# A change to a kernel

A Trainium2 kernel in Tile for eight cores. Each change is traced through the code before it is run; then its result is given, and at the end why.

## The inputs

From the reference program:

~~~python
D_MODEL = 1024
BATCH = 1
SEQ = 1024
DEPTH = 1
D_MIX = D_MODEL
GDN_HEADS = 4
GDN_DK = 128
GDN_DV = 128
MLSTM_HEADS = 4
MLSTM_DK = 128
MLSTM_DV = 128
N_DIR = 2
CONV_K = 5
CHUNK = 64
PEER_HEADS = 8
PEER_NKEYS = 128
PEER_N = PEER_NKEYS * PEER_NKEYS
PEER_DKEY = 256
PEER_TOPK = 16
PEER_BLOCK = 128
EPS = 1e-6
GDN_QK = GDN_HEADS * GDN_DK
GDN_V = GDN_HEADS * GDN_DV
ML_QK = MLSTM_HEADS * MLSTM_DK
ML_V = MLSTM_HEADS * MLSTM_DV
SPLIT_SIZES = (GDN_QK, GDN_QK, GDN_V, GDN_V, N_DIR * GDN_HEADS, N_DIR * GDN_HEADS,
               ML_QK, ML_QK, ML_V, ML_V, N_DIR * MLSTM_HEADS, N_DIR * MLSTM_HEADS)
D_IN = sum(SPLIT_SIZES)
kernel_name = "hybrid_gdn_mlstm_peer_block"
_drawn_inputs = setup_float32
def setup_float32(seed: int = 0) -> dict:
    key = jax.random.key(0)
    ks = jax.random.split(key, 20)
    f32 = jnp.float32
    nrm = lambda k, shp, sc: jax.random.normal(k, shp, f32) * sc
    dt = jnp.exp(jax.random.uniform(ks[5], (DEPTH, N_DIR, GDN_HEADS), f32,
                                    np.log(1e-3).astype(np.float32), np.log(1e-1).astype(np.float32)))
    return {
        "x": nrm(ks[0], (BATCH, SEQ, D_MODEL), 1.0),
        "norm1_g": 1.0 + nrm(ks[1], (DEPTH, D_MODEL), 0.02),
        "w_in": nrm(ks[2], (DEPTH, D_MODEL, D_IN), D_MODEL ** -0.5),
        "conv_w": nrm(ks[3], (DEPTH, 2 * GDN_QK + GDN_V, CONV_K), CONV_K ** -0.5),
        "gdn_a_log": jnp.log(jax.random.uniform(ks[4], (DEPTH, N_DIR, GDN_HEADS), f32, 1.0, 16.0)),
        "gdn_dt_bias": jnp.log(jnp.expm1(dt)),
        "gdn_norm_g": 1.0 + nrm(ks[6], (DEPTH, GDN_DV), 0.02),
        "mlstm_i_bias": nrm(ks[7], (DEPTH, N_DIR, MLSTM_HEADS), 0.1),
        "mlstm_f_bias": jax.random.uniform(ks[8], (DEPTH, N_DIR, MLSTM_HEADS), f32, 3.0, 6.0),
        "mlstm_norm_g": 1.0 + nrm(ks[9], (DEPTH, ML_V), 0.02),
        "w_out": nrm(ks[10], (DEPTH, D_MIX, D_MODEL), D_MIX ** -0.5),
        "norm2_g": 1.0 + nrm(ks[11], (DEPTH, D_MODEL), 0.02),
        "peer_wq": nrm(ks[12], (DEPTH, D_MODEL, PEER_HEADS * PEER_DKEY), D_MODEL ** -0.5),
        "peer_keys": nrm(ks[13], (DEPTH, PEER_HEADS, 2, PEER_NKEYS, PEER_DKEY // 2), (PEER_DKEY // 2) ** -0.5),
        "peer_u": nrm(ks[14], (DEPTH, PEER_N, D_MODEL), D_MODEL ** -0.5),
        "peer_v": nrm(ks[15], (DEPTH, PEER_N, D_MODEL), PEER_HEADS ** -0.5),
        "normf_g": 1.0 + nrm(ks[16], (D_MODEL,), 0.02),
    }
def setup_float32(seed=0):
    import zlib
    import numpy as np
    out = dict(_drawn_inputs(seed))
    spreads = {}
    factors = {'gdn_norm_g': 35.623,
     'mlstm_i_bias': 7.752,
     'mlstm_norm_g': 41.871,
     'normf_g': 23.404,
     'norm2_g': 16.866}
    for name, (base, spread) in spreads.items():
        noise = np.random.default_rng([zlib.crc32(name.encode()), seed]).standard_normal(out[name].shape)
        drawn = base * np.exp(spread * noise) if base else spread * noise
        out[name] = __import__('jax').numpy.asarray(drawn.astype(out[name].dtype))
    for name, factor in factors.items():
        out[name] = (out[name] * factor).astype(out[name].dtype)
    return out
def setup_inputs():
    return {k: jnp.asarray(v).astype(jnp.bfloat16) for k, v in setup_float32(0).items()}
~~~

## The kernel

This version passes the check below. Parts that the changes do not touch are left out, as marked.

~~~python
import numpy as np
import concourse.bass as bass
import concourse.tile as tile
from concourse import mybir
from concourse.kernels.custom_comms.mesh import tile_mesh_allgather_device, tile_mesh_alltoall_device
dt = mybir.dt
F32, F16, BF, I32 = dt.float32, dt.float16, dt.bfloat16, dt.int32
ALU = mybir.AluOpType
ACT = mybir.ActivationFunctionType
AX = mybir.AxisListType
GROUPS = [list(range(8))]
ALL = ("core_a", "core_b", "hbm")
EPS = 1e-6
DBG = None
def input_shard_spec():
    return {"peer_u": (None, ALL, None), "peer_v": (None, ALL, None)}
def _consts():
    i = np.arange(128)
    ident = np.eye(128)
    bd = lambda s: (i[:, None] // s == i[None, :] // s) * 1.0
    c16 = np.concatenate(
        [
# ... lines 23 to 30 left out
            np.tile(i[None, :], (128, 1)),
# ... lines 32 to 48 left out
    ci = np.concatenate([np.tile(i[None, :], (128, 1)), np.tile(np.array(codes)[None, :], (128, 1))], 1).astype(np.int32)
    return c16, c32, perm, core, ci
def kernel(tc, ins, outs):
    nc = tc.nc
    T, V, S, G, Y = nc.tensor, nc.vector, nc.scalar, nc.gpsimd, nc.sync
# ... lines 54 to 61 left out
    dd = pid % 2
    def bc(ap, n):
        return ap.unsqueeze(2).to_broadcast([ap.shape[0], ap.shape[1], n])
    def bcm(ap, n):
        return ap.unsqueeze(1).to_broadcast([ap.shape[0], n, ap.shape[1]])
    v8 = lambda ap: ap.rearrange("p (a b) -> p a b", a=8)
    def dbg(name, ap):
        if DBG is not None:
            DBG(nc, name, ap)
    win = ins["w_in"][0].rearrange("(k p) c -> p k c", p=128)
    x = ins["x"][0]
    cpool = tc.alloc_tile_pool(name="cst", bufs=1)
    c16 = cpool.tile([128, c16n.shape[1]], F16, name="c16")
    c32 = cpool.tile([128, 384], F32, name="c32")
    perm = cpool.tile([128, 128], F16, name="perm")
    core = cpool.tile([128, 16], F32, name="core")
    ci = cpool.tile([128, 178], I32, name="ci")
    id16, J16, m_bd, m_o16, m_o32, m_o64, m_sl, m_iu, iota = (c16[:, 128 * n : 128 * n + 128] for n in range(9))
    id32, tri32, one32 = (c32[:, 128 * n : 128 * n + 128] for n in range(3))
    eps = cpool.tile([128, 1], F32, name="eps")
    V.memset(eps[:], EPS)
    onesb = cpool.tile([128, 128], BF, name="onesb")
    V.memset(onesb[:], 1.0)
    rs16 = cpool.tile([128, 1], F32, name="rs16")
    ln16 = cpool.tile([128, 1], F32, name="ln16")
    V.memset(ln16[:], float(np.log(16.0)))
    lnq = cpool.tile([128, 1], F32, name="lnq")
    V.memset(lnq[:], float(-0.5 * np.log(128.0)))
    big = tc.alloc_tile_pool(name="big", bufs=1)
    UT = big.tile([128, 8, 2048], BF, name="UT")
    keysT = big.tile([128, 16, 128], BF, name="keysT", tag="kt")
    h2T = big.tile([128, 2, 8, 64], F16, name="h2T", tag="h2T")
    S.preload_act_table_set("natural_log_exp_and_others")
    pA = tc.alloc_tile_pool(name="pA", bufs=1)
    pw = tc.alloc_tile_pool(name="pw", bufs=2)
    dpool = tc.alloc_tile_pool(name="dram", bufs=1, space=bass.MemoryType.DRAM)
    ps = tc.alloc_tile_pool(name="ps", bufs=2, space=bass.MemoryType.PSUM)
    def P1():
        return ps.tile([128, 512], F32, tag="b1", name="b1", bufs=5)
    def P16():
        return ps.tile([128, 1024], F16, tag="b1", name="b1h", bufs=5)
    def Q1():
        return ps.tile([128, 512], F32, tag="bg", name="bg", bufs=3)
    def Q16():
        return ps.tile([128, 1024], F16, tag="bg", name="bgh", bufs=3)
    v4 = lambda ap: ap.rearrange("p (a b) -> p a b", a=4)
    HS = [slice(0, 512), slice(512, 1024)]
    Y.dma_start(out=perm[:], in_=permd[bass.ds(dd, 1), :, :].rearrange("a p f -> (a p) f"))
    xs = big.tile([128, 8, 1024], BF, name="xs", tag="hx")
    def ldx(j):
        Y.dma_start(out=xs[:, j, :], in_=x[bass.ds((dd * (7 - 2 * j) + j) * 128, 128), :])
    g1T = cpool.tile([128, 8], BF, name="g1T")
    OFF = [0, 512, 1024, 2064, 2576, 3088]
    Wraw = [pA.tile([128, 8, 128], BF, name=f"W{g}") for g in range(6)]
    Wg = [w[:].bitcast(F16) for w in Wraw]
    Wgt = pA.tile([128, 8, 32], BF, name="Wgt")
    Wvg = pA.tile([128, 8, 160], F16, name="Wvg")
    def ldw(g):
        Y.dma_start(out=Wraw[g][:], in_=win[:, :, bass.ds(hh * 128 + OFF[g], 128)])
    for j in range(4):
        ldx(j)
    S.dma_start(out=g1T[:], in_=ins["norm1_g"][0].rearrange("(k p) -> p k", p=128), allow_slow_non_contiguous=True)
    S.dma_start(out=core[:], in_=cored[bass.ds(pid, 1), :, :].rearrange("a p f -> (a p) f"))
# ... lines 125 to 133 left out
    cw = pA.tile([128, 3, 5], BF, name="cw")
    for g in range(3):
        Y.dma_start(out=cw[:, g, :], in_=ins["conv_w"][0][bass.ds(hh * 128 + 512 * g, 128), :])
    bia = pA.tile([128, 4, 8], BF, name="bia")
# ... lines 138 to 142 left out
    xo = pA.tile([128, 1024], BF, name="xo")
    Y.dma_start(out=xo[:], in_=x[bass.ds(pid * 128, 128), :])
    Wz8 = big.tile([128, 8, 512], BF, name="Wz0", tag="sc")
    Y.dma_start(out=Wz8[:], in_=win[:, :, 1536:2048])
    Wz9 = [pA.tile([128, 4, 512], BF, name=f"Wz1{hf}", tag=f"z{hf}") for hf in range(2)]
    for hf in range(2):
        Y.dma_start(out=Wz9[hf][:], in_=win[:, hf * 4 : hf * 4 + 4, 3600:4112])
    ngb = pA.tile([128, 640], BF, name="ngb")
# ... lines 151 to 156 left out
    ss = pA.tile([128, 9], F32, name="ss")
    rs = pA.tile([128, 9], F32, name="rs")
    def rsqrt(out, in_, scale, tmpname, bias=None):
        t = pw.tile(list(in_.shape), F32, name=tmpname, tag=tmpname)
        S.activation(t[:], in_, ACT.Ln, bias=eps[:], scale=scale)
        if bias is None:
            S.activation(out, t[:], ACT.Exp, scale=-0.5)
        else:
            S.activation(out, t[:], ACT.Exp, scale=-0.5, bias=bias)
    xTa = pA.tile([128, 8, 1024], F16, name="xT", tag="y")
    def xT(k, sl):
        return xTa[:, k, sl]
    G.tensor_tensor(Wvg[:, :, 128:160], Wgt[:], bc(g1T[:], 32), op=ALU.mult)
    G.tensor_tensor(Wvg[:, :, 0:128], Wraw[5][:], bc(g1T[:], 128), op=ALU.mult)
    va = pA.tile([128, 8, 129], F16, name="va")
    V.memset(va[:, :, 128:129], 1.0)
    gsl = pw.tile([128, 32, 8], F32, name="gsl", tag="dmn")
    for g in (1, 0, 2, 3, 4):
        G.tensor_tensor(Wg[g], Wraw[g][:], bc(g1T[:], 128), op=ALU.mult)
    for j in range(8):
        jk = pw.tile([128, 1024], BF, name="jk", tag="dif")
        xn = pw.tile([128, 1024], F16, name="xn", tag="xn")
# ... lines 179 to 184 left out
        pt = P16()
# ... lines 186 to 204 left out
    weff = pA.tile([128, 3, 5], F32, name="weff")
# ... lines 206 to 208 left out
    dg = pA.tile([128, 3, 5, 128], F16, name="dg", tag="dg")
    def taps(g):
        for tp in range(5):
            V.tensor_scalar(dg[:, g, tp, :], id16, weff[:, g, tp : tp + 1], None, op0=ALU.mult)
    def proj(P, g, n):
        p = P()
        for k in range(8):
            T.matmul(p[:], lhsT=Wg[g][:, k, :], rhs=xT(k, HS[n]), start=k == 0, stop=k == 7)
        return p
    pps, cvs = {}, {}
    def projpad(P, g, n):
        if n == 0:
            pps[g] = pA.tile([128, 1028], F16, name=f"pp{g}", tag=f"pp{g % 2}")
            G.memset(pps[g][:, 0:2], 0.0)
            G.memset(pps[g][:, 1026:1028], 0.0)
        p = proj(P, g, n)
        (V.tensor_copy if n and g == 1 else S.copy)(pps[g][:, 2 + n * 512 : 514 + n * 512], p[:])
    def convsilu(P, g, n):
        if n == 0:
            cvs[g] = pA.tile([128, 1024], F16, name=f"cv{g}")
        c, pp = cvs[g], pps[g]
        p = P()
        for tp in range(5):
            T.matmul(p[:], lhsT=dg[:, g, tp, :], rhs=pp[:, tp + n * 512 : tp + n * 512 + 512], start=tp == 0, stop=tp == 4)
        e = pw.tile([128, 512], F32, name="se", tag="se")
        S.activation(e[:], p[:], ACT.Exp, scale=-1.0)
        S.activation(e[:], e[:], ACT.Ln, bias=1.0)
        S.activation(e[:], e[:], ACT.Exp, scale=-1.0)
        V.tensor_tensor(c[:, HS[n]], p[:], e[:], op=ALU.mult)
    def l2n(P, g, n):
        hs, c = HS[n], cvs[g]
        sq = pw.tile([128, 512], BF, name="sq", tag="dif")
        V.tensor_tensor(sq[:], c[:, hs], c[:, hs], op=ALU.mult)
        rn = pw.tile([128, 512], F32, name="rn", tag="dmn")
        pn = P()
        T.matmul(pn[:], lhsT=onesb[:], rhs=sq[:], start=True, stop=True)
        S.activation(rn[:], pn[:], ACT.Ln, bias=eps[:])
        if g:
            S.activation(rn[:], rn[:], ACT.Exp, scale=-0.5)
        else:
            S.activation(rn[:], rn[:], ACT.Exp, scale=-0.5, bias=lnq[:])
        V.tensor_tensor(c[:, hs], c[:, hs], rn[:], op=ALU.mult)
    bsel = pA.tile([128, 4, 8], F32, name="bsel")
    V.tensor_tensor(bsel[:], bia[:], bcm(core[:, 2:10], 4), op=ALU.mult)
    b4 = pA.tile([128, 4], F32, name="b4")
    V.reduce_sum(b4[:], bsel[:], axis=AX.X)
    gx = pA.tile([128, 8, 4], F32, name="gx")
    V.reduce_sum(gx[:].rearrange("p a b -> p (a b)"), gsl[:], axis=AX.X)
    zg = pA.tile([128, 8, 4], F32, name="zg")
    V.tensor_scalar(zg[:, :, 0], gx[:, :, 0], b4[:, 1:2], None, op0=ALU.add)
# ... lines 259 to 261 left out
    sp = pA.tile([128, 8, 4], F32, name="sp")
# ... lines 263 to 266 left out
    ea = pA.tile([128, 1], F32, name="ea")
    S.activation(ea[:], b4[:, 0:1], ACT.Exp)
    gg = pA.tile([128, 8], F32, name="gg")
    V.tensor_scalar(gg[:], sp[:, :, 0], ea[:], -1.0, op0=ALU.mult, op1=ALU.mult)
    beta = pA.tile([128, 8], F32, name="beta")
    S.activation(beta[:], sp[:, :, 1], ACT.Exp, scale=-1.0)
    lf = pA.tile([128, 8], F32, name="lf")
    V.tensor_scalar(lf[:], sp[:, :, 3], -1.0, None, op0=ALU.mult)
    lnb = pA.tile([128, 8], F32, name="lnb")
    V.tensor_scalar(lnb[:], sp[:, :, 1], -1.0, None, op0=ALU.mult)
    nbeta = pA.tile([128, 8], F32, name="nbeta")
    V.tensor_scalar(nbeta[:], beta[:], -1.0, None, op0=ALU.mult)
    cs = pA.tile([128, 32], F32, name="cs")
    gcum, gl = cs[:, 0:8], cs[:, 8:16]
    Ebc = pA.tile([128, 1024], F16, name="Ebc")
    DT = pA.tile([128, 8, 128], F16, name="DT")
    Dm = pA.tile([128, 8, 128], F16, name="Dm")
    eg = pA.tile([128, 8], F32, name="eg")
    gt = pA.tile([128, 8], F32, name="gt")
    egl = pA.tile([128, 8], F32, name="egl")
    nbe = pA.tile([128, 8], F32, name="nbe")
    def cumul():
        pc = P1()
        T.matmul(pc[:, 0:8], lhsT=tri32, rhs=gg[:], start=True, stop=True)
        T.matmul(pc[:, 8:16], lhsT=one32, rhs=gg[:], start=True, stop=True)
        T.matmul(pc[:, 16:24], lhsT=tri32, rhs=lf[:], start=True, stop=True)
        T.matmul(pc[:, 24:32], lhsT=one32, rhs=lf[:], start=True, stop=True)
        V.tensor_copy(cs[:], pc[:, 0:32])
    def decay(n):
        h4 = slice(n * 4, n * 4 + 4)
        pgb = P1()
        for b in range(4):
            T.matmul(pgb[:, b * 128 : b * 128 + 128], lhsT=gg[:, n * 4 + b : n * 4 + b + 1].to_broadcast([128, 128]), rhs=tri32, start=True, stop=True)
        dif = pw.tile([128, 4, 128], F32, name="dif", tag="dif")
        V.tensor_tensor(dif[:], v4(pgb[:]), bc(gcum[:, h4], 128), op=ALU.subtract)
        dmn = pw.tile([128, 4, 128], F32, name="dmn", tag="dmn")
        V.tensor_scalar(dmn[:], dif[:], 0.0, None, op0=ALU.min)
        V.tensor_scalar(dif[:], dif[:], 0.0, None, op0=ALU.max)
        for b in range(4):
            S.activation(Dm[:, n * 4 + b, :], dif[:, b, :], ACT.Exp, scale=-1.0, bias=lnb[:, n * 4 + b : n * 4 + b + 1])
        V.tensor_tensor(Dm[:, h4, :], Dm[:, h4, :], bcm(m_sl, 4), op=ALU.mult)
        S.activation(Ebc[:, HS[n]], pgb[:], ACT.Exp)
        S.activation(DT[:, h4, :], dmn[:], ACT.Exp)
        G.tensor_tensor(DT[:, h4, :], DT[:, h4, :], bcm(m_iu, 4), op=ALU.mult)
    def colexp():
        S.activation(eg[:], gcum, ACT.Exp)
        S.activation(gt[:], gl, ACT.Exp)
        V.tensor_tensor(egl[:], gl, gcum, op=ALU.subtract)
        S.activation(egl[:], egl[:], ACT.Exp)
        V.tensor_tensor(nbe[:], nbeta[:], eg[:], op=ALU.mult)
    N = Dm
    QK = DT
    vb = pA.tile([128, 8, 128], F16, name="vb")
    kbe = pA.tile([128, 8, 128], F16, name="kbe")
    kd = pA.tile([128, 8, 128], F16, name="kd")
    ktv = pA.tile([128, 8, 128], F16, name="ktv")
    mq = pA.tile([128, 1024], F16, name="mq")
    mk = pA.tile([128, 1024], F16, name="mk")
    gz = pA.tile([128, 2, 4, 128], F16, name="gz")
    Y1 = pA.tile([128, 8, 256], F16, name="Y1")
    pre = pA.tile([128, 9], F32, name="pre")
    Fc = pA.tile([128, 8], F32, name="Fc")
    av = pA.tile([128, 8], F32, name="av")
    avr = pA.tile([8, 128], F32, name="avr")
    Mc = pA.tile([128, 8], F32, name="Mc")
    Mb = big.tile([128, 1024], F32, name="Mb", tag="x2")
    enm = pA.tile([128, 8], F32, name="enm")
    avd = dpool.tile([8, 128], F32, name="avd")
    Md = dpool.tile([8, 128], F32, name="Md")
    def runmax():
        V.memset(pre[:], 0.0)
        V.tensor_tensor_scan(pre[:, 1:9], cs[:, 24:32], cs[:, 24:32], 0.0, op0=ALU.add, op1=ALU.bypass)
        V.tensor_tensor(Fc[:], cs[:, 16:24], pre[:, 0:8], op=ALU.add)
        V.tensor_tensor(av[:], zg[:, :, 2], Fc[:], op=ALU.subtract)
        pa = P1()
        T.transpose(pa[0:8, 0:128], av[:], id32)
        V.tensor_copy(avr[:], pa[0:8, 0:128])
        S.dma_start(out=avd[:], in_=avr[:])
        S.dma_start(out=Mb[:], in_=avd[:].rearrange("a b -> (a b)").partition_broadcast(128))
    def runmax2():
        V.tensor_tensor_scan(Mb[:], Mb[:], Mb[:], 0.0, op0=ALU.max, op1=ALU.max)
        S.dma_start(out=Md[:].rearrange("a b -> (a b)").unsqueeze(0), in_=Mb[0:1, :])
        S.dma_start(out=Mc[:], in_=Md[:].rearrange("a b -> b a"), allow_slow_non_contiguous=True)
        V.tensor_tensor(enm[:], Fc[:], Mc[:], op=ALU.add)
        S.activation(enm[:], enm[:], ACT.Exp, scale=-1.0)
    Pm = [pA.tile([128, (8 - j) * 128], F16, name=f"Pm{j}") for j in range(8)]
    def decays(j0, n):
        for j in range(j0, j0 + n):
            w = (8 - j) * 128
            S.activation(Pm[j][:, 0:w], Mb[:, j * 128 :], ACT.Exp, scale=-1.0, bias=av[:, j : j + 1])
            G.affine_select(Pm[j][:, 0:128], Pm[j][:, 0:128], pattern=[[1, 128]], compare_op=ALU.is_ge, fill=0.0, base=0, channel_multiplier=-1)
    def qk(hf):
        kT, qT = cvs[1], cvs[0]
        pq = Q1()
        for b in range(4):
            sl = slice((hf * 4 + b) * 128, (hf * 4 + b) * 128 + 128)
            T.matmul(pq[:, b * 128 : b * 128 + 128], lhsT=kT[:, sl], rhs=qT[:, sl], start=True, stop=True)
        h4 = slice(hf * 4, hf * 4 + 4)
        V.tensor_tensor(QK[:, h4, :], v4(pq[:]), DT[:, h4, :], op=ALU.mult)
        G.tensor_tensor(qT[:, HS[hf]], qT[:, HS[hf]], Ebc[:, HS[hf]], op=ALU.mult)
    def ktok():
        ptk = Q16()
        for b in range(8):
            T.transpose(ptk[:, b * 128 : b * 128 + 128], cvs[1][:, b * 128 : b * 128 + 128], id16)
        S.copy(ktv[:], v8(ptk[:]))
        G.tensor_tensor(kbe[:], ktv[:], bc(nbe[:], 128), op=ALU.mult)
        G.tensor_tensor(kd[:], ktv[:], bc(egl[:], 128), op=ALU.mult)
    def vtok():
        ptv = Q16()
        for b in range(8):
            T.transpose(ptv[:, b * 128 : b * 128 + 128], cvs[2][:, b * 128 : b * 128 + 128], id16)
        S.copy(vb[:], v8(ptv[:]))
        G.tensor_tensor(vb[:], vb[:], bc(beta[:], 128), op=ALU.mult)
    def mproj(g, n):
        p = proj(Q1, g, n)
        if g == 3:
            S.copy(mq[:, HS[n]], p[:])
        else:
            S.mul(mk[:, HS[n]], p[:], 128.0**-0.5)
    hos = {}
    def own_h():
        jk = pw.tile([128, 1024], BF, name="jk", tag="dif")
        xon = pw.tile([128, 1024], F16, name="xn", tag="xn")
        S.activation(jk[:], xo[:], ACT.Square, accum_out=ss[:, 8:9])
        rsqrt(rs[:, 8:9], ss[:, 8:9], 1.0 / 1024, "rt1")
        V.tensor_scalar(xon[:], xo[:], rs[:, 8:9], None, op0=ALU.mult)
        hos["n"] = xon
    def own_t():
        xon = hos["n"]
        pt = Q16()
        for k in range(8):
            T.transpose(pt[:, k * 128 : k * 128 + 128], xon[:, k * 128 : k * 128 + 128], id16)
        hoT = pw.tile([128, 8, 128], F16, name="hoT", tag="xn")
        V.tensor_tensor(hoT[:], v8(pt[:]), bc(g1T[:], 128), op=ALU.mult)
        hos["t"] = hoT
    def bg_qv():
        taps(0)
        projpad(Q1, 0, 0)
        yield
        projpad(Q1, 0, 1)
        taps(2)
        yield
        convsilu(Q1, 0, 0)
        yield
        convsilu(Q1, 0, 1)
        yield
        projpad(Q1, 2, 0)
        yield
        projpad(Q1, 2, 1)
        yield
        l2n(Q1, 0, 0)
        yield
        l2n(Q1, 0, 1)
        yield
        ktok()
        yield
        convsilu(Q1, 2, 0)
        yield
        convsilu(Q1, 2, 1)
        yield
        qk(0)
# ... lines 428 to 446 left out
    def bg_ml():
# ... lines 448 to 452 left out
        def gzmm(n):
            p = Q1()
            for k in range(8):
                T.matmul(p[:], lhsT=hoT[:, k, :], rhs=Wz8[:, k, :] if n == 0 else Wz9[k // 4][:, k % 4, :], start=k == 0, stop=k == 7)
            t = pw.tile([128, 512], F32, name="gzt", tag="se")
            S.activation(t[:], p[:], ACT.Exp, scale=-1.0)
            S.activation(t[:], t[:], ACT.Ln, bias=1.0)
            S.activation(t[:], t[:], ACT.Exp, scale=-1.0)
            return p, t
        def gzev(n, p, t):
            gv = gz[:, n, :, :]
            if n == 0:
                V.tensor_tensor(t[:], p[:], t[:], op=ALU.mult)
                V.tensor_tensor(gv, v4(t[:]), bcm(ngb[:, 0:128], 4), op=ALU.mult)
            else:
                V.tensor_tensor(gv, v4(t[:]), v4(ngb[:, 128:640]), op=ALU.mult)
        def pmm(j):
            w = (8 - j) * 128
            r = []
            for c0 in range(0, w, 512):
                cw_ = min(512, w - c0)
                pq = Q1()
                T.matmul(pq[:, 0:cw_], lhsT=mk[:, j * 128 : j * 128 + 128], rhs=mq[:, j * 128 + c0 : j * 128 + c0 + cw_], start=True, stop=True)
                V.tensor_tensor(Pm[j][:, c0 : c0 + cw_], pq[:, 0:cw_], Pm[j][:, c0 : c0 + cw_], op=ALU.mult)
        def pvo(b):
            po = Q1()
            for j in range(b + 1):
                T.matmul(po[:, 0:129], lhsT=Pm[j][:, (b - j) * 128 : (b - j) * 128 + 128], rhs=va[:, j, :], start=j == 0, stop=j == b)
            dn = pw.tile([128, 1], F32, name="dn", tag="dn")
            V.tensor_scalar(dn[:], po[:, 128:129], -1.0, enm[:, b : b + 1], op0=ALU.mult, op1=ALU.max)
            V.tensor_tensor(dn[:], po[:, 128:129], dn[:], op=ALU.max)
            V.reciprocal(dn[:], dn[:])
            S.activation(Y1[:, bass.ds(dd * (7 - 2 * b) + b, 1), 128:256], po[:, 0:128].unsqueeze(1), ACT.Copy, scale=dn[:])
        pmm(0)
        yield
# ... lines 488 to 512 left out
        def __init__(self, *gens):
            self.q = [g() for g in gens]
        def fill(self, n=1):
            while n and self.q:
                try:
                    next(self.q[0])
                    n -= 1
                except StopIteration:
                    self.q.pop(0)
        def until(self, left):
            while len(self.q) > left:
                self.fill()
    bg = Bg(bg_qv, bg_ml)
    fill = bg.fill
    taps(1)
    projpad(P1, 1, 0)
    projpad(P1, 1, 1)
    fill()
    convsilu(P1, 1, 0)
    cumul()
    fill()
    convsilu(P1, 1, 1)
    l2n(P1, 1, 0)
    decay(0)
    fill()
    l2n(P1, 1, 1)
    decay(1)
    runmax()
    colexp()
    kT = cvs[1]
    NT = pA.tile([128, 8, 128], F16, name="NT")
    Tm, TT, Pa, PaT, Z = (pA.tile([128, 8, 128], F16, name=n) for n in ("Tm", "TT", "Pa", "PaT", "Z"))
    No = [pA.tile([128, 8, 128], F16, name=f"No{i}") for i in range(3)]
    for hf in range(2):
        h4 = slice(hf * 4, hf * 4 + 4)
        pk = P1()
        for b in range(4):
            sl = slice((hf * 4 + b) * 128, (hf * 4 + b) * 128 + 128)
            T.matmul(pk[:, b * 128 : b * 128 + 128], lhsT=kT[:, sl], rhs=kT[:, sl], start=True, stop=True)
        V.tensor_tensor(N[:, h4, :], v4(pk[:]), Dm[:, h4, :], op=ALU.mult)
        fill()
        ptn = P16()
        for b in range(4):
            T.transpose(ptn[:, b * 128 : b * 128 + 128], N[:, hf * 4 + b, :], id16)
        S.copy(NT[:, h4, :], v4(ptn[:, 0:512]))
        V.tensor_tensor(Pa[:, h4, :], N[:, h4, :], bcm(m_bd, 4), op=ALU.mult)
        V.tensor_tensor(PaT[:, h4, :], NT[:, h4, :], bcm(m_bd, 4), op=ALU.mult)
        V.tensor_tensor(Tm[:, h4, :], Pa[:, h4, :], bcm(id16, 4), op=ALU.add)
        V.tensor_tensor(TT[:, h4, :], PaT[:, h4, :], bcm(id16, 4), op=ALU.add)
        for i, m in enumerate([m_o16, m_o32, m_o64]):
            G.tensor_tensor(No[i][:, h4, :], NT[:, h4, :], bcm(m, 4), op=ALU.mult)
    def mm4(hf, lhs, rhs):
        p = P1()
        for b in range(4):
            T.matmul(p[:, b * 128 : b * 128 + 128], lhsT=lhs[:, hf * 4 + b, :], rhs=rhs[:, hf * 4 + b, :], start=True, stop=True)
        return v4(p[:])
    for lv in range(3):
        for hf in range(2):
            h4 = slice(hf * 4, hf * 4 + 4)
            a = mm4(hf, PaT, Pa)
            b_ = mm4(hf, Pa, PaT)
            S.copy(Pa[:, h4, :], a)
            S.copy(PaT[:, h4, :], b_)
            fill()
        for hf in range(2):
# ... lines 578 to 584 left out
    for lv in range(3):
        for hf in range(2):
            h4 = slice(hf * 4, hf * 4 + 4)
            a = mm4(hf, No[lv], Tm)
            (S.copy if hf else V.tensor_copy)(Z[:, h4, :], a)
        fill()
        for hf in range(2):
# ... lines 592 to 602 left out
    nwT = pA.tile([128, 8, 128], F16, name="nwT", tag="NT")
    for hf in range(2):
        a = mm4(hf, kbe, TT)
        S.copy(nwT[:, hf * 4 : hf * 4 + 4, :], a)
    St = pA.tile([128, 128], F16, name="St")
    V.memset(St[:], 0.0)
    for b in range(8):
        pv = P1()
        T.matmul(pv[:, 0:128], lhsT=TT[:, b, :], rhs=vb[:, b, :], start=True, stop=False)
        T.matmul(pv[:, 0:128], lhsT=nwT[:, b, :], rhs=St[:], start=False, stop=True)
        vn = pw.tile([128, 128], F16, name="vn", tag="vn")
        V.tensor_copy(vn[:], pv[:, 0:128])
        if b < 7:
            pS = P1()
            T.matmul(pS[:, 0:128], lhsT=kd[:, b, :], rhs=vn[:], start=True, stop=True)
        po = P1()
        T.matmul(po[:, 0:128], lhsT=qd[:, b * 128 : b * 128 + 128], rhs=St[:], start=True, stop=False)
        T.matmul(po[:, 0:128], lhsT=QK[:, b, :], rhs=vn[:], start=False, stop=True)
        if b < 7:
            V.scalar_tensor_tensor(St[:], St[:], gt[:, b : b + 1], pS[:, 0:128], op0=ALU.mult, op1=ALU.add)
        S.copy(Y1[:, bass.ds(dd * (7 - 2 * b) + b, 1), 0:128], po[:, 0:128].unsqueeze(1))
        fill(2)
    bg.until(0)
    dbg("Y1", Y1[:])
    g2b = pA.tile([128, 1024], BF, name="g2b", tag="dg")
    Y.dma_start(out=g2b[:], in_=ins["norm2_g"][0].partition_broadcast(128))
    wo = []
    for m in range(8):
        wo.append(pA.tile([128, 1024], BF, name=f"wo{m}", tag=f"W{m}" if m < 6 else f"pp{m - 6}"))
        Y.dma_start(out=wo[m][:], in_=ins["w_out"][0][m * 128 : m * 128 + 128, :])
    wqA = pA.tile([128, 4, 2048], BF, name="wqA", tag="y")
# ... lines 634 to 636 left out
    for k in range(4, 8):
        w = pA.tile([128, 2048], BF, name=f"wq{k}", tag=f"z{k - 4}" if k < 6 else f"f{k}")
        wqs.append(w[:])
        Y.dma_start(out=w[:], in_=ins["peer_wq"][0][k * 128 : k * 128 + 128, :])
    R1 = big.tile([128, 8, 256], F16, name="R1", tag="x2")
    tile_mesh_alltoall_device(tc, R1[:], Y1[:], replica_groups=GROUPS)
    R1v = R1[:].rearrange("p (h d) f -> p h d f", d=2)
    yss = pA.tile([128, 8], F32, name="yss")
    yr = pA.tile([128, 8], F32, name="yr")
    y16 = pA.tile([128, 8, 128], F16, name="y16", tag="No0")
    yT = pA.tile([128, 8, 128], F16, name="yT", tag="No1")
    warm = Q1()
    def keep(n, dep):
        for _ in range(n):
            T.matmul(warm[:], lhsT=id16, rhs=dep, start=True, stop=True)
    keep(10, Y1[:, 2:4, :])
    pys = []
    for n in range(2):
        py = P1()
        T.matmul(py[:], lhsT=id16, rhs=R1v[:, 2 * n : 2 * n + 2, 0, :], start=True, stop=False)
        T.matmul(py[:], lhsT=J16, rhs=R1v[:, 2 * n : 2 * n + 2, 1, :], start=False, stop=True)
        pys.append(py)
    keep(8, R1[:, 0:2, :])
    yz = pw.tile([128, 2, 4, 128], F16, name="yz", tag="dmn")
    for n in range(2):
        ysq = pw.tile([128, 512], F32, name="ysq", tag="dif")
        S.activation(ysq[:], pys[n][:], ACT.Square)
        V.tensor_tensor(yz[:, n], pys[n][:].rearrange("p (h x d) -> p h x d", h=2, x=2), gz[:, :, 2 * n : 2 * n + 2, :].rearrange("p x h d -> p h x d"), op=ALU.mult)
        V.reduce_sum(yss[:, n * 4 : n * 4 + 4], v4(ysq[:]), axis=AX.X)
    rsqrt(yr[:], yss[:], 1.0 / 128, "rt3")
    for n in range(2):
        pt = P16()
        m4 = slice(n * 4, n * 4 + 4)
        V.tensor_tensor(y16[:, m4, :], yz[:, n], bc(yr[:, m4], 128), op=ALU.mult)
        for a in range(4):
            T.transpose(pt[:, a * 128 : a * 128 + 128], y16[:, n * 4 + a, :], id16)
        (S.copy if n else V.tensor_copy)(yT[:, m4, :], v4(pt[:, 0:512]))
    keep(4, yz[:, 0])
    x2 = big.tile([128, 1024], F32, name="x2", tag="x2")
    s2 = pA.tile([128, 4], F32, name="s2")
    jk2 = pA.tile([128, 1024], BF, name="jk2", tag="No2")
    pxs = [P1(), P1()]
    for m in range(4):
        for n in range(2):
            T.matmul(pxs[n][:], lhsT=yT[:, m, :], rhs=wo[(m % 2) * 4 + m // 2][:, HS[n]], start=m == 0, stop=False)
    for n in range(2):
        for m in range(4, 8):
            T.matmul(pxs[n][:], lhsT=yT[:, m, :], rhs=wo[(m % 2) * 4 + m // 2][:, HS[n]], start=False, stop=m == 7)
    hq = pA.tile([128, 1024], F16, name="hq", tag="Z")
    hqT = pA.tile([128, 8, 128], F16, name="hqT", tag="Pa")
    for n in range(2):
        ns = HS[n]
        V.tensor_tensor(x2[:, ns], pxs[n][:], xo[:, ns], op=ALU.add)
        S.activation(jk2[:, ns], x2[:, ns], ACT.Square, accum_out=s2[:, n : n + 1])
        V.scalar_tensor_tensor(hq[:, ns], x2[:, ns], 1.0 / 16, g2b[:, ns], op0=ALU.mult, op1=ALU.mult)
        pt = P16()
        for k in range(4):
            T.transpose(pt[:, k * 128 : k * 128 + 128], hq[:, (n * 4 + k) * 128 : (n * 4 + k) * 128 + 128], id16)
        S.copy(hqT[:, n * 4 : n * 4 + 4, :], v4(pt[:, 0:512]))
        keep(4, hq[:, ns])
    dbg("x2", x2[:])
    V.tensor_tensor(s2[:, 2:3], s2[:, 0:1], s2[:, 1:2], op=ALU.add)
    rsqrt(rs16[:], s2[:, 2:3], 1.0 / 1024, "rt4", bias=ln16[:])
    dgr = pA.tile([128, 128], F16, name="dgr")
    V.tensor_scalar(dgr[:], id16, rs16[:], None, op0=ALU.mult)
    ph = [P1(), P1()]
    for n in range(2):
        for k in range(4):
            T.matmul(ph[n][:, k * 128 : k * 128 + 128], lhsT=hq[:, (n * 4 + k) * 128 : (n * 4 + k) * 128 + 128], rhs=dgr[:], start=True, stop=True)
    h2all = big.tile([128, 2, 8, 512], F16, name="h2all", tag="hx")
    for a in range(2):
        for n in range(2):
            (S.copy if n else V.tensor_copy)(h2T[:, a, n * 4 : n * 4 + 4, :], v4(ph[n][:])[:, :, a * 64 : a * 64 + 64])
    with tc.collective(replica_groups=GROUPS, shared_outs=[h2all[:, 0], h2all[:, 1]], sems=2) as cc:
        for a in range(2):
            cc.remote_dma_broadcast_einops(h2all[:, a], h2T[:, a].rearrange("p k t -> p (k t)"), remote_sem=cc.sems[a], repeat="R p f -> S p R f")
        for a in range(2):
            cc.wait_inc(cc.sems[a], 16, acquire=[h2all[:, a]])
    qy = [pA.tile([128, 4, 128], F16, name=f"qy{q}", tag=f"Pm{q}") for q in range(4)]
    for q in range(4):
        p = P1()
        for n in range(4):
            for k in range(8):
                T.matmul(p[:, n * 128 : n * 128 + 128], lhsT=wqs[k][:, (q * 4 + n) * 128 : (q * 4 + n) * 128 + 128], rhs=hqT[:, k, :], start=k == 0, stop=k == 7)
        S.copy(qy[q][:], p[:].rearrange("p (a b) -> p a b", a=4))
    sc = big.tile([128, 2048], F32, name="sc", tag="sc")
    for q in range(4):
        p = P1()
        for n in range(4):
            T.matmul(p[:, n * 128 : n * 128 + 128], lhsT=qy[q][:, n, :], rhs=keysT[:, q * 4 + n, :], start=True, stop=True)
        V.scalar_tensor_tensor(
            sc[:, q * 512 : q * 512 + 512].bitcast(I32).rearrange("p (a b) -> p a b", a=4), p[:].bitcast(I32).rearrange("p (a b) -> p a b", a=4), -128, bcm(ci[:, 0:128], 4), op0=ALU.bitwise_and, op1=ALU.bitwise_or
        )
    dbg("sc", sc[:])
    ps.release()
    dpool.release()
    pw.release()
    pA.release()
    pB = tc.alloc_tile_pool(name="pB", bufs=1)
    pv_ = tc.alloc_tile_pool(name="pv", bufs=3)
    ps = tc.alloc_tile_pool(name="ps2", bufs=2, space=bass.MemoryType.PSUM)
    act = pB.tile([128, 4, 8, 16, 32], F16, name="act")
    Vs = pB.tile([128, 16, 1024], BF, name="Vs")
    Y.dma_start(out=Vs[:], in_=ins["peer_v"][0].rearrange("(j p) d -> p j d", p=128))
    gfb = pB.tile([128, 1024], BF, name="gfb")
    S.dma_start(out=gfb[:], in_=ins["normf_g"][:].partition_broadcast(128))
    imat = big.tile([128, 128, 16], F16, name="imat", tag="kt")
    G.tensor_copy(imat[:], bc(iota, 16))
    St3 = big.tile([128, 8, 128], F16, name="St3", tag="h2T")
    G.memset(St3[:], 0.0)
    def uphase(j, n):
        p = ps.tile([128, 512], F32, tag="u", name="pu", bufs=4)
        for k in range(8):
            T.matmul(p[:].rearrange("p (r t) -> p r t", r=8), lhsT=UT[:, k, j * 128 : j * 128 + 128], rhs=h2all[:, n, :, k * 64 : k * 64 + 64], start=k == 0, stop=k == 7)
        return S.activation(act[:, 2 * n : 2 * n + 2, :, j, :].rearrange("p q r t -> p r q t"), p[:].rearrange("p (r q t) -> p r q t", r=8, q=2), ACT.Gelu)
    s16 = pB.tile([128, 16, 16], F32, name="s16")
    for g in range(16):
        src = sc[:, g * 128 : g * 128 + 128]
        V.max(out=s16[:, g, 0:8], in_=src)
        sc2 = pv_.tile([128, 128], F32, name="sc2", tag="sc2", bufs=2)
        V.match_replace(out=sc2[:], in_to_replace=s16[:, g, 0:8], in_values=src, imm_value=-3.0e38)
        V.max(out=s16[:, g, 8:16], in_=sc2[:])
    ii = pB.tile([128, 256], I32, name="ii")
    V.tensor_scalar(ii[:], s16[:].rearrange("p a b -> p (a b)").bitcast(I32), 127, None, op0=ALU.bitwise_and)
    idf = pB.tile([128, 8, 2, 16], F16, name="idf")
    V.tensor_copy(idf[:].rearrange("p a b c -> p (a b c)"), ii[:])
    CB = pB.tile([128, 8, 50], F32, name="CB")
# ... lines 764 to 769 left out
    V.tensor_tensor(CB[:, :, 42:50], sv[:, :, 0, 8:16], sv[:, :, 1, 0:1].to_broadcast([128, 8, 8]), op=ALU.add)
    CBi = CB[:].bitcast(I32)
    V.scalar_tensor_tensor(CBi, CBi, -256, bcm(ci[:, 128:178], 8), op0=ALU.bitwise_and, op1=ALU.bitwise_or)
    best = pB.tile([128, 8, 16], F32, name="best")
    for h in range(8):
        V.max(out=best[:, h, 0:8], in_=CB[:, h, :])
        cb2 = pv_.tile([128, 50], F32, name="cb2", tag="cb2")
        V.match_replace(out=cb2[:], in_to_replace=best[:, h, 0:8], in_values=CB[:, h, :], imm_value=-3.0e38)
        V.max(out=best[:, h, 8:16], in_=cb2[:])
    bi = best[:].rearrange("p a b -> p (a b)").bitcast(I32)
    IJ = pB.tile([128, 3, 128], F32, name="IJ")
    gate = IJ[:, 2, :].rearrange("p (a b) -> p a b", a=8)
    V.tensor_tensor(gate, best[:], best[:, :, 0:1].to_broadcast([128, 8, 16]), op=ALU.subtract)
    S.activation(gate, gate, ACT.Exp, scale=rs16[:])
    zs = pB.tile([128, 8], F32, name="zs")
    V.reduce_sum(zs[:], gate, axis=AX.X)
    V.reciprocal(zs[:], zs[:])
    V.tensor_tensor(gate, gate, bc(zs[:], 16), op=ALU.mult)
    cI = pB.tile([128, 2, 128], I32, name="cI")
    V.tensor_scalar(cI[:, 0, :], bi, 4, 15, op0=ALU.logical_shift_right, op1=ALU.bitwise_and)
    V.tensor_scalar(cI[:, 1, :], bi, 15, None, op0=ALU.bitwise_and)
    cF = pB.tile([128, 2, 128], F16, name="cF")
    V.tensor_copy(cF[:], cI[:])
    for q in range(2):
        for hf in range(2):
            E = V if q == 0 else G
            eq = pB.tile([128, 64, 16], F16, name=f"eq{q}", tag="eq")
            V.tensor_tensor(eq[:], bc(cF[:, q, hf * 64 : hf * 64 + 64], 16), bcm(iota[:, 0:16], 64), op=ALU.is_equal)
            e4 = eq[:].rearrange("p (h k) i -> p h k i", h=4)
            E.tensor_tensor(e4, e4, idf[:, hf * 4 : hf * 4 + 4, q, :].unsqueeze(2).to_broadcast([128, 4, 16, 16]), op=ALU.mult)
            V.reduce_sum(IJ[:, q, hf * 64 : hf * 64 + 64], eq[:], axis=AX.X)
    dbg("IJ", IJ[:])
    IJT = pB.tile([128, 3, 128], F16, name="IJT")
    Gs, Gr = {}, {}
    def ijt():
        ptj = ps.tile([128, 512], F32, tag="g", name="pg", bufs=4)
        for q in range(3):
            T.transpose(ptj[:, q * 128 : q * 128 + 128], IJ[:, q, :], id32)
        V.tensor_copy(IJT[:].rearrange("p a b -> p (a b)"), ptj[:, 0:384])
    def gbatch(m):
        q, hf = m // 2, m % 2
        tsl = slice(m * 16, m * 16 + 16)
        if hf == 0:
            Gs[q] = pv_.tile([128, 128, 32], F16, name="Gs", tag="Gs", bufs=2)
        A = pv_.tile([128, 128, 16], F16, name="A", tag="A", bufs=2)
        B = pv_.tile([128, 128, 16], F16, name="B", tag="B", bufs=2)
        V.tensor_tensor(A[:], imat[:], bcm(IJT[:, 0, tsl], 128), op=ALU.is_equal)
        V.tensor_tensor(A[:], A[:], bcm(IJT[:, 2, tsl], 128), op=ALU.mult)
        V.tensor_tensor(B[:], imat[:], bcm(IJT[:, 1, tsl], 128), op=ALU.is_equal)
        for t4 in range(4):
            pgt = ps.tile([128, 512], F32, tag="g", name="pg", bufs=4)
            for tt in range(4):
                T.matmul(pgt[:, tt * 128 : tt * 128 + 128], lhsT=B[:, :, t4 * 4 + tt], rhs=A[:, :, t4 * 4 + tt], start=True, stop=True)
            o = hf * 16 + t4 * 4
            (V.tensor_copy if t4 == 3 and m < 5 else S.copy)(Gs[q][:, :, o : o + 4].rearrange("p i t -> p t i"), pgt[:].rearrange("p (t i) -> p t i", t=4))
        if hf == 1:
            Gr[q] = pB.tile([128, 8, 512], F16, name="Gr", tag="gr", bufs=3)
            tile_mesh_alltoall_device(tc, Gr[q][:], Gs[q][:].rearrange("p (s i) t -> p s (i t)", s=8), replica_groups=GROUPS)
    def gmul(q, lo, hi):
        a = act[:, q, :, lo:hi, :].rearrange("p r i t -> p r (i t)")
        V.tensor_tensor(a, a, Gr[q][:, :, lo * 32 : hi * 32], op=ALU.mult)
    Pr = {}
    def vphase(q, fill):
        Pp = pv_.tile([128, 8, 8, 32], F16, name="Pp", tag="Gs", bufs=2)
        for c in range(8):
            p = ps.tile([128, 512], F32, tag="g", name="pvv", bufs=4)
            for i in range(16):
                T.matmul(p[:, 0:256].rearrange("p (r t) -> p r t", r=8), lhsT=Vs[:, i, c * 128 : c * 128 + 128], rhs=act[:, q, :, i, :], start=i == 0, stop=i == 15)
            (S.copy if c % 2 or q < 2 else V.tensor_copy)(Pp[:, :, c, :], p[:, 0:256].rearrange("p (r t) -> p r t", r=8))
            fill(c)
        Pr[q] = pB.tile([128, 8, 256], F16, name="Pr", tag="gr", bufs=3)
        tile_mesh_alltoall_device(tc, Pr[q][:], Pp[:].rearrange("p s c t -> p s (c t)"), replica_groups=GROUPS)
    s3 = pB.tile([128, 4], F32, name="s3")
    of = pB.tile([128, 1024], BF, name="of")
    oall = big.tile([128, 8, 1024], BF, name="oall", tag="hx")
    outv = outs[0][0].rearrange("(r p) f -> p r f", p=128)
    def tsum(q):
        sl = slice(q * 32, q * 32 + 32)
        if q == 3:
            p = ps.tile([128, 512], F32, tag="g", name="psm", bufs=4)
            for r in range(8):
                T.matmul(p[:, 0:256], lhsT=id16, rhs=Pr[q][:, r, :], start=r == 0, stop=r == 7)
            V.tensor_copy(St3[:, :, sl], p[:, 0:256].rearrange("p (c t) -> p c t", c=8))
        else:
            sm = pv_.tile([128, 4, 256], F32, name="sm", tag="A", bufs=2)
            V.tensor_tensor(sm[:], Pr[q][:, 0:4, :], Pr[q][:, 4:8, :], op=ALU.add)
            V.tensor_tensor(sm[:, 0:2, :], sm[:, 0:2, :], sm[:, 2:4, :], op=ALU.add)
            V.tensor_tensor(St3[:, :, sl], sm[:, 0, :].rearrange("p (c t) -> p c t", c=8), sm[:, 1, :].rearrange("p (c t) -> p c t", c=8), op=ALU.add)
    def tail(q):
        sl = slice(q * 32, q * 32 + 32)
        for n in range(2):
            po = ps.tile([128, 512], F32, tag="u", name="pfin", bufs=4)
            for c in range(4):
                T.matmul(po[:, c * 128 : c * 128 + 128], lhsT=St3[:, n * 4 + c, :], rhs=id16, start=True, stop=True)
            V.tensor_tensor(x2[sl, HS[n]], x2[sl, HS[n]], po[sl, :], op=ALU.add)
            S.activation(of[sl, HS[n]], x2[sl, HS[n]], ACT.Square, accum_out=s3[sl, n : n + 1])
        V.tensor_tensor(s3[sl, 2:3], s3[sl, 0:1], s3[sl, 1:2], op=ALU.add)
        S.activation(s3[sl, 3:4], s3[sl, 2:3], ACT.Ln, scale=1.0 / 1024, bias=eps[sl, :])
        for n in range(2):
            V.tensor_tensor(x2[sl, HS[n]], x2[sl, HS[n]], gfb[sl, HS[n]], op=ALU.mult)
        S.activation(s3[sl, 2:3], s3[sl, 3:4], ACT.Exp, scale=-0.5)
        V.tensor_scalar(of[sl, HS[0]], x2[sl, HS[0]], s3[sl, 2:3], None, op0=ALU.mult)
        S.mul(of[sl, HS[1]], x2[sl, HS[1]], s3[sl, 2:3])
        tile_mesh_allgather_device(tc, oall[sl, :, :], of[sl, :], "R P F -> S P R F", replica_groups=GROUPS)
        Y.dma_start(out=outv[sl, :, :], in_=oall[sl, :, :])
    for j in range(4):
        uphase(j, 0)
    for j in range(16):
        lastg = uphase(j, 1)
        if 4 <= j + 4 < 16:
            uphase(j + 4, 0)
        if j == 9:
            ijt()
        if j == 15:
            gmul(0, 0, 13)
        if j >= 11:
            gbatch(j - 11)
    with tc.issue_after(lastg.ins):
        S.preload_act_table_set("natural_log_exp_and_others")
    def at(**kw):
        return lambda c: kw[f"c{c}"]() if f"c{c}" in kw else None
    with tc.manual_schedule(engines={mybir.EngineType.PE, mybir.EngineType.Activation, mybir.EngineType.DVE, mybir.EngineType.Pool}):
        gmul(0, 13, 16)
        vphase(0, at(c1=lambda: gbatch(5), c3=lambda: gbatch(6), c5=lambda: gbatch(7), c7=lambda: gmul(1, 0, 16)))
        vphase(1, at(c4=lambda: tsum(0), c6=lambda: (gmul(2, 0, 16), tail(0))))
        vphase(2, at(c1=lambda: gmul(3, 0, 16), c2=lambda: tsum(1), c4=lambda: tail(1)))
        vphase(3, at(c2=lambda: tsum(2), c4=lambda: tail(2)))
        tsum(3)
        tail(3)
    ps.release()
    pv_.release()
    pB.release()
    big.release()
    cpool.release()
~~~

## The check

Each version is built for the chip and then run in the instruction-level simulator with its race detector on. The run must end, and the outputs must be finite and agree with the reference within bounds. A version can fail by a data race, a semaphore race, a deadlock, NaN or inf, wrong values, a read of memory that it has not written, or a refusal by the build. The simulator fills memory that was never written with NaN and refuses most reads of bytes that still belong to an earlier tile. Tile gives a tile its slot at its first write; tiles of one tag take their slots in the order in which the code first writes them, while other ready work may be reordered; a deadlock over slots is found when the kernel is built. The race detector takes semaphore waits and drains, with what follows from them, as order. Queue order serves between TensorE's matmuls and transposes, except in the row-tile case below; on another engine it does not order a compute instruction's write after an earlier compute instruction's read, whatever the distance. It also counts as data races, when nothing orders them, two engines on one PSUM bank and 32-partition quadrant, reads included; two matmuls from different row tiles of one tiling mode into one bank and quadrant; and two Pool instructions in which different Q7 cores both read or both write the same 16 partitions, the cores being counted from each operand's start partition. A wait on an engine's compute instruction covers its earlier compute instructions. Most reads of SBUF or PSUM bytes last written under another tensor's name are refused, padding included.

## Change 1, to the kernel above

~~~diff
--- before.py
+++ after.py
@@ -648,30 +648,39 @@
     warm = Q1()
     def keep(n, dep):
         for _ in range(n):
-            T.matmul(warm[:], lhsT=id16, rhs=dep, start=True, stop=True)
-    keep(10, Y1[:, 2:4, :])
+            T.matmul(warm[0 : dep.shape[1], :], lhsT=dep, rhs=c16[:, 0:512], start=True, stop=True)
+    keep(6, Y1[:, 3, 0:128])
     pys = []
     for n in range(2):
         py = P1()
         T.matmul(py[:], lhsT=id16, rhs=R1v[:, 2 * n : 2 * n + 2, 0, :], start=True, stop=False)
         T.matmul(py[:], lhsT=J16, rhs=R1v[:, 2 * n : 2 * n + 2, 1, :], start=False, stop=True)
         pys.append(py)
-    keep(8, R1[:, 0:2, :])
+    keep(5, R1[:, 0, 0:128])
     yz = pw.tile([128, 2, 4, 128], F16, name="yz", tag="dmn")
-    for n in range(2):
-        ysq = pw.tile([128, 512], F32, name="ysq", tag="dif")
-        S.activation(ysq[:], pys[n][:], ACT.Square)
+    ysq = pw.tile([128, 512], F32, name="ysq", tag="dif")
+    ysj = pw.tile([128, 128], BF, name="ysj", tag="ysj", bufs=1)
+    def yzmul(n):
         V.tensor_tensor(yz[:, n], pys[n][:].rearrange("p (h x d) -> p h x d", h=2, x=2), gz[:, :, 2 * n : 2 * n + 2, :].rearrange("p x h d -> p h x d"), op=ALU.mult)
-        V.reduce_sum(yss[:, n * 4 : n * 4 + 4], v4(ysq[:]), axis=AX.X)
+    S.activation(ysq[:], pys[0][:], ACT.Square)
+    yzmul(1)
+    yzmul(0)
+    V.reduce_sum(yss[:, 0:4], v4(ysq[:]), axis=AX.X)
+    for a in range(4):
+        S.activation(ysj[:], pys[1][:, a * 128 : a * 128 + 128], ACT.Square, accum_out=yss[:, 4 + a : 5 + a])
+    keep(3, yz[:, 0, 0, :])
     rsqrt(yr[:], yss[:], 1.0 / 128, "rt3")
+    keep(4, ysj[:])
     for n in range(2):
         pt = P16()
         m4 = slice(n * 4, n * 4 + 4)
-        V.tensor_tensor(y16[:, m4, :], yz[:, n], bc(yr[:, m4], 128), op=ALU.mult)
+        if n == 0:
+            V.tensor_tensor(y16[:, m4, :], yz[:, n], bc(yr[:, m4], 128), op=ALU.mult)
         for a in range(4):
+            if n:
+                S.mul(y16[:, 4 + a, :], yz[:, 1, a, :], yr[:, 4 + a : 5 + a])
             T.transpose(pt[:, a * 128 : a * 128 + 128], y16[:, n * 4 + a, :], id16)
-        (S.copy if n else V.tensor_copy)(yT[:, m4, :], v4(pt[:, 0:512]))
-    keep(4, yz[:, 0])
+        V.tensor_copy(yT[:, m4, :], v4(pt[:, 0:512]))
     x2 = big.tile([128, 1024], F32, name="x2", tag="x2")
     s2 = pA.tile([128, 4], F32, name="s2")
     jk2 = pA.tile([128, 1024], BF, name="jk2", tag="No2")
@@ -689,11 +698,7 @@
         V.tensor_tensor(x2[:, ns], pxs[n][:], xo[:, ns], op=ALU.add)
         S.activation(jk2[:, ns], x2[:, ns], ACT.Square, accum_out=s2[:, n : n + 1])
         V.scalar_tensor_tensor(hq[:, ns], x2[:, ns], 1.0 / 16, g2b[:, ns], op0=ALU.mult, op1=ALU.mult)
-        pt = P16()
-        for k in range(4):
-            T.transpose(pt[:, k * 128 : k * 128 + 128], hq[:, (n * 4 + k) * 128 : (n * 4 + k) * 128 + 128], id16)
-        S.copy(hqT[:, n * 4 : n * 4 + 4, :], v4(pt[:, 0:512]))
-        keep(4, hq[:, ns])
+        keep(4, hq[:, n * 512 : n * 512 + 128])
     dbg("x2", x2[:])
     V.tensor_tensor(s2[:, 2:3], s2[:, 0:1], s2[:, 1:2], op=ALU.add)
     rsqrt(rs16[:], s2[:, 2:3], 1.0 / 1024, "rt4", bias=ln16[:])
@@ -712,21 +717,31 @@
             cc.remote_dma_broadcast_einops(h2all[:, a], h2T[:, a].rearrange("p k t -> p (k t)"), remote_sem=cc.sems[a], repeat="R p f -> S p R f")
         for a in range(2):
             cc.wait_inc(cc.sems[a], 16, acquire=[h2all[:, a]])
-    qy = [pA.tile([128, 4, 128], F16, name=f"qy{q}", tag=f"Pm{q}") for q in range(4)]
-    for q in range(4):
+    for n in range(2):
+        pt = P16()
+        for k in range(4):
+            T.transpose(pt[:, k * 128 : k * 128 + 128], hq[:, (n * 4 + k) * 128 : (n * 4 + k) * 128 + 128], id16)
+        (S.copy if n else V.tensor_copy)(hqT[:, n * 4 : n * 4 + 4, :], v4(pt[:, 0:512]))
+    sc = big.tile([128, 2048], F32, name="sc", tag="sc")
+    def query(q):
+        qy = pA.tile([128, 4, 128], F16, name=f"qy{q}", tag=f"Pm{q}")
         p = P1()
         for n in range(4):
             for k in range(8):
                 T.matmul(p[:, n * 128 : n * 128 + 128], lhsT=wqs[k][:, (q * 4 + n) * 128 : (q * 4 + n) * 128 + 128], rhs=hqT[:, k, :], start=k == 0, stop=k == 7)
-        S.copy(qy[q][:], p[:].rearrange("p (a b) -> p a b", a=4))
-    sc = big.tile([128, 2048], F32, name="sc", tag="sc")
-    for q in range(4):
-        p = P1()
+        S.copy(qy[:], v4(p[:]))
+        return qy
+    def score(q, qy):
+        p = Q1()
         for n in range(4):
-            T.matmul(p[:, n * 128 : n * 128 + 128], lhsT=qy[q][:, n, :], rhs=keysT[:, q * 4 + n, :], start=True, stop=True)
-        V.scalar_tensor_tensor(
-            sc[:, q * 512 : q * 512 + 512].bitcast(I32).rearrange("p (a b) -> p a b", a=4), p[:].bitcast(I32).rearrange("p (a b) -> p a b", a=4), -128, bcm(ci[:, 0:128], 4), op0=ALU.bitwise_and, op1=ALU.bitwise_or
-        )
+            T.matmul(p[:, n * 128 : n * 128 + 128], lhsT=qy[:, n, :], rhs=keysT[:, q * 4 + n, :], start=True, stop=True)
+        V.scalar_tensor_tensor(v4(sc[:, q * 512 : q * 512 + 512].bitcast(I32)), v4(p[:].bitcast(I32)), -128, bcm(ci[:, 0:128], 4), op0=ALU.bitwise_and, op1=ALU.bitwise_or)
+    last = query(0)
+    for q in range(1, 4):
+        nxt = query(q)
+        score(q - 1, last)
+        last = nxt
+    score(3, last)
     dbg("sc", sc[:])
     ps.release()
     dpool.release()
@@ -878,21 +893,21 @@
         lastg = uphase(j, 1)
         if 4 <= j + 4 < 16:
             uphase(j + 4, 0)
-        if j == 9:
+        if j == 6:
             ijt()
         if j == 15:
             gmul(0, 0, 13)
-        if j >= 11:
-            gbatch(j - 11)
+        if j >= 8:
+            gbatch(j - 8)
     with tc.issue_after(lastg.ins):
         S.preload_act_table_set("natural_log_exp_and_others")
     def at(**kw):
         return lambda c: kw[f"c{c}"]() if f"c{c}" in kw else None
     with tc.manual_schedule(engines={mybir.EngineType.PE, mybir.EngineType.Activation, mybir.EngineType.DVE, mybir.EngineType.Pool}):
         gmul(0, 13, 16)
-        vphase(0, at(c1=lambda: gbatch(5), c3=lambda: gbatch(6), c5=lambda: gbatch(7), c7=lambda: gmul(1, 0, 16)))
-        vphase(1, at(c4=lambda: tsum(0), c6=lambda: (gmul(2, 0, 16), tail(0))))
-        vphase(2, at(c1=lambda: gmul(3, 0, 16), c2=lambda: tsum(1), c4=lambda: tail(1)))
+        vphase(0, at(c2=lambda: gmul(1, 0, 16), c6=lambda: gmul(2, 0, 16)))
+        vphase(1, at(c1=lambda: gmul(3, 0, 16), c4=lambda: tsum(0), c6=lambda: tail(0)))
+        vphase(2, at(c2=lambda: tsum(1), c4=lambda: tail(1)))
         vphase(3, at(c2=lambda: tsum(2), c4=lambda: tail(2)))
         tsum(3)
         tail(3)
~~~

### Trace

**Step 1. Hunks in order.**
- H1: `keep` now uses `dep` as lhsT and `c16[:, 0:512]` as rhs, writing `warm` (PSUM tag `bg`). There is one `ysq` (tag `dif`) and a new `ysj` (256 B, tag `ysj`, bufs=1). `yss[:, 4:8]` comes from ScalarE accumulators, and half of `y16` from `S.mul`.
- H2: the `hq` transposes leave the x2 loop; `keep` reads 128 columns of `hq`.
- H3: transposes go after the collective. `query` uses tag `b1`, `score` uses tag `bg`, and the two are interleaved.
- H4: `ijt` at j=6, `gbatch(0..7)` at j=8..15, and `gmul` calls move. Tags: `Gs` 2 slots, `gr` 3, `A`/`B` 2, PSUM `g` 4 and `u` 4.

**Step 2. `keep` shapes.** `Y1[:, 3, 0:128]`, `R1[:, 0, 0:128]`, `yz[:, 0, 0, :]`, `ysj[:]` and `hq[:, n*512 : n*512+128]` are all [128, 128]. So `dep.shape[1]` is 128, and the output is [128, 512] F32: 2048 B, one bank. Stationary operand 128×128 and moving operand 128×512 are within the engine's size. `ysj` is BF against F16; `qy` (F16) against `keysT` (BF) mixes the same two 2-byte types. The columns 0:512 are `id16, J16, m_bd, m_o16`, which earlier work already consumes, `J16` apart. Nothing reads `warm`, so its values reach no output.

**Step 3. Who wrote each `dep`?** Eight dynamic copies fill `Y1` blocks before `bg.until(0)`, in both halves. `R1` is filled by the all-to-all. `yzmul(1)` and `yzmul(0)` both precede `keep(3, yz...)`. The four Squares precede `keep(4, ysj[:])`. Both halves of `hq` are written just before their `keep`. `R1` shares tag `x2` with `x2`; its last read, `keep(5, R1...)`, precedes `x2`'s first write in code, so the slot release covers it. No unwritten read appears.

**Step 4. Statistics.** `yss[:, 0:4]` is the sum over `v4(ysq)` of `pys[0]`. For a=0..3, `pys[1][:, a*128 : a*128+128]` accumulates into column 4+a: columns 4, 5, 6, 7. That equals the old reduction. `ysj` rounds only the discarded squares; the accumulator adds fp32 results, as the Trainium skill describes for ScalarE. `rsqrt` reads all eight columns afterwards. `yzmul` takes the old operands; its order 1, 0 is harmless.

**Step 5. Could the two engines collide on a `pys` bank?** ScalarE squares `pys[0]` and `pys[1]` while VectorE multiplies both. Reads against reads do collide in one bank and quadrant, but Tile serializes different-engine accesses to the same bank of a tensor. The four writes of `ysj` and its PE reads are tracked tile accesses too. No unordered pair is found.

**Step 6. `y16`.** For n=1, `S.mul(y16[:, 4+a, :], yz[:, 1, a, :], yr[:, 4+a:5+a])` runs before transpose a. Old code scaled block 4+a by the same scalar. Both `yT` copies go to VectorE with F16 SBUF output. Values agree.

**Step 7. Moved transposes.** `hq` (tag `Z`) stays live until its last transpose, and `hqT` is complete before `query(0)` reads all eight k. PSUM `b1` has 5 slots. `pxs`, `ph`, two `pt` and four query tiles are allocated, each drained by a copy or add not waiting on a later `b1` tile. `warm` has its last write in the x2 loop, so its `bg` slot frees before or during `score`.

**Step 8. `query`/`score`.** Calls run query 0, query 1, score 0, query 2, score 1, query 3, score 2, score 3. Each `qy{q}` has its own `Pm{q}` slot: 1024 B against 2048, 1792, 1536 and 1280. `v4` gives [128, 4, 128] on both bitcasts, the former view. All 2048 columns of `sc` are written. The `sc` tile equals `Wz8` in bytes, 8192.

**Step 9. Space.** Only `ysj` adds: 256 B. From printed shapes with 32 B padding:
- `cst` 5312 (taking `c16` as the nine visible blocks).
- `big` 32768+4096+2048+16384+8192+4096 = 67584.
- `pA` about 122496, of which 1568 is small tiles.
- `pw` 4×4096+512+64+192 = 17152.

The sum is 212544, or 212800 with `ysj`, against about 208 KiB. That leaves almost nothing for left-out tiles or a wider `c16`. The left-out lines prevent a closed total, so a refusal for space stays a real possibility, unproved.

**Step 10. `Gs` and scratch.** `Gs[0]`, `Gs[1]` take the two slots at m=0, 2. `Gs[2]` at m=4 needs all-to-all 0 to have read `Gs[0]`; `Gs[3]` at m=6 needs all-to-all 1. `Pp` 0 follows `Gs[2]`, and `Pp` 1 follows `Gs[3]`. `ijt` at j=6 precedes `gbatch(0)` at j=8, and `IJ` is complete before the loop. PSUM `g`+`u` is still 8 banks.

**Step 11. Does `gr` form a cycle?** `Gr[0..2]` fill three slots at m=1, 3, 5. `Gr[3]`, at m=7 (j=15), must take `Gr[0]`'s slot. `gmul(0, 0, 13)` is earlier, but `gmul(0, 13, 16)` also reads `Gr[0]` and appears later, first in the manual block. So all-to-all 3 must wait for a VectorE instruction written after it. That instruction needs `Gr[0]` and `act` columns 13..15 from `uphase`, none of which depends on `Gr[3]`. If DVE order is chained from `gbatch(7)`, that call's A and B builds need only `A`/`B` slots, freed by matmuls whose copies need `Gs[2]`, hence all-to-all 0. No data or slot edge returns to all-to-all 3, and other ready work may pass a waiting allocation. A cycle would need the block entry to hold back `gmul(0, 13, 16)` until all-to-all 3 is scheduled; no printed line shows that.

**Step 12. Remaining `gr` users.** `Pr[0]` follows `Gr[1]`, last read by `gmul(1, 0, 16)` at vphase 0 c2. `Pr[1]` follows `Gr[2]`, read at c6. `Pr[2]` follows `Gr[3]`, read at vphase 1 c1. `Pr[3]` follows `Pr[0]`, read by `tsum(0)` at vphase 1 c4. All reads precede the replacing write in code.

**Step 13. Coverage of the tail.** `gmul` 0 (0..13, 13..16), 1, 2 and 3 each run once before their `vphase`. `tsum` and `tail` 0..3 each run once, in pairs, after their `Pr`. ScalarE copies in `gbatch` 5..7 now fall near the Gelu run; Copy sits in every table set per the Trainium skill.

**Step 14. Weighing.** Values, shapes and writers agree. The riskiest new access is `Gr[3]`'s write over `Gr[0]`; it is ordered by the slot release after `gmul(0, 13, 16)`, which does not depend on it. Residual risks are a build-time deadlock if the manual block acts as a barrier, then SBUF space. A pass is the forecast.

Verdict before the run: it passes the check (chance of passing: 71 in 100).

### Result

The version passed the check.

## Why change 1 passed

A near version produced NaN or inf:

~~~text
concourse.bass_interp.WorkerFailure: Worker process crashed during simulation: 1 (exit code 1), 2 (exit code 1), 3 (exit code 1), 4 (exit code 1), 5 (exit code 1), 6 (exit code 1), 7 (exit code 1), 8 (exit code 1)
Worker 1 raised bass_rust.NonfiniteError: the PE array's copy of I-1463's weights has 32 nan elements, 1.5625%
(The other workers' errors are in this exception's `raised`, and on stderr.)
~~~

From that version to this one:

~~~diff
--- before.py
+++ after.py
@@ -660,5 +660,5 @@
     yz = pw.tile([128, 2, 4, 128], F16, name="yz", tag="dmn")
     ysq = pw.tile([128, 512], F32, name="ysq", tag="dif")
-    ysj = pw.tile([128, 128], F32, name="ysj", tag="dif")
+    ysj = pw.tile([128, 128], BF, name="ysj", tag="ysj", bufs=1)
     def yzmul(n):
         V.tensor_tensor(yz[:, n], pys[n][:].rearrange("p (h x d) -> p h x d", h=2, x=2), gz[:, :, 2 * n : 2 * n + 2, :].rearrange("p x h d -> p h x d"), op=ALU.mult)
@@ -671,5 +671,5 @@
     keep(3, yz[:, 0, 0, :])
     rsqrt(yr[:], yss[:], 1.0 / 128, "rt3")
-    keep(4, yr[:].bitcast(F16))
+    keep(4, ysj[:])
     for n in range(2):
         pt = P16()
~~~

The place that could most easily have broken is an operand of a matmul whose product nobody reads. `keep` now loads `dep` as the weights, and the simulator stops on weights that hold NaN, whatever becomes of `warm`. That rule comes from the message.

The near version had `keep(4, yr[:].bitcast(F16))`. `yr` is [128, 8] F32, so the view is [128, 16] F16, 2048 elements. The message's 32 NaN elements at 1.5625% give 32 / 0.015625 = 2048, exactly that view. The message names only "I-1463", so the instruction is inferred, but the size fits this view and not the other 128-column `keep` operands of 16384 elements. A finite fp32 value does not make its 16-bit halves finite as fp16: the low half is mantissa bits of any pattern, and some of those have an all-ones fp16 exponent with a nonzero fraction, which is a NaN.

The passing version loads `keep(4, ysj[:])`. `ysj` is declared `BF`, is written as BF by the four Square activations and is read as BF, so no bitcast turns its finite squares into NaN patterns. Its own tag with `bufs=1` gives it 256 B; in the near version it was F32 on tag `dif`. The other `keep` operands are also read in the dtype in which they were written.

On a chip. No chip run of this version is shown, and a pass in the simulator leaves that open.

The trace in hindsight. Steps 2 and 3 came nearest to the deciding point. They establish [128, 128] shapes, dtypes, writers and that `warm` reaches no output, but never ask whether the weights are finite as read, which is what the near version failed on.

Step 2's "which earlier work already consumes" does not cover `J16`: its first printed use comes after `keep(6, ...)`. Step 9's total of 212544 recounts correctly, and 212800 with `ysj`; its left-out tiles are unseen, and the result settles that the build fits. Step 11's doubt about the manual block holding back `gmul(0, 13, 16)` was a guess about the builder; the pass settles that no such deadlock arises.

To carry over. When a change makes a tile the weights of a dummy matmul, check that the bytes are finite in the dtype in which they are read: an F32 tile bitcast to F16 can hold NaN patterns even if the product is discarded.
